# A change to a kernel

A Trainium2 kernel in Tile. Each change is traced through the code before it is run; then its result is given, and at the end why.

## The inputs

From the reference program:

~~~python
D_MODEL = 1024
BATCH = 1
SEQ = 256
DEPTH = 1
GLA_HEADS = 4
GLA_DK = 64
GLA_DV = 128
GLA_LOWRANK = 16
GLA_TAU = 16.0
GLA_CHUNK = 64
MOBA_HEADS = 8
MOBA_DH = 64
MOBA_BLOCK = 256
MOBA_TOPK = 3
MOBA_QCHUNK = 128
REL_BUCKETS = 32
REL_MAX_DIST = 128
MEM_LEN = 256
MEM_HEADS = 4
MEM_DH = 128
N_GROUPS = 4
EXPERTS_PER_GROUP = 8
N_EXPERTS = N_GROUPS * EXPERTS_PER_GROUP
TOPK_IN_GROUP = 2
D_EXPERT = 512
MOE_BLOCK = 128
EPS = 1e-6
GLA_QK = GLA_HEADS * GLA_DK
GLA_V = GLA_HEADS * GLA_DV
MOBA_W = MOBA_HEADS * MOBA_DH
MEM_W = MEM_HEADS * MEM_DH
IN_SPLITS = (GLA_QK, GLA_QK, GLA_V, GLA_V, GLA_LOWRANK, MOBA_W, MOBA_W, MOBA_W, D_MODEL, D_MODEL)
D_IN = sum(IN_SPLITS)
SPLIT_POINTS = tuple(sum(IN_SPLITS[:i + 1]) for i in range(len(IN_SPLITS) - 1))
DEPTH_2 = 2
DIFF_HEADS = 4
DIFF_HEAD_DIM = 64
DIFF_WIDTH = DIFF_HEADS * 2 * DIFF_HEAD_DIM
SB_HEADS = 8
SB_HEAD_DIM = 64
SB_WIDTH = SB_HEADS * SB_HEAD_DIM
IN_COLS = 3 * DIFF_WIDTH + 3 * SB_WIDTH + 2 * D_MODEL
def setup_inputs(seed=0):
    out = dict(first_inputs(seed))
    for name, value in second_inputs(seed + 1).items():
        if name != "x":
            out[name + "_2"] = value
    return out
def setup_inputs(seed=0):
    import zlib
    import numpy as np
    out = dict(_drawn_inputs(seed))
    spreads = {}
    factors = {'g_mem': 4.167,
     'g_cross': 3.888,
     'b_gate_2': 8.0,
     'diff_subln_2': 4.814,
     'norm_ffn_2': 3.074,
     'norm_final_2': 8.043,
     'g_moe': 3.242,
     'b_router_group': 8.0,
     'b_router_expert': 3.523}
    for name, (base, spread) in spreads.items():
        noise = np.random.default_rng([zlib.crc32(name.encode()), seed]).standard_normal(out[name].shape)
        drawn = base * np.exp(spread * noise) if base else spread * noise
        out[name] = __import__('jax').numpy.asarray(drawn.astype(out[name].dtype))
    for name, factor in factors.items():
        out[name] = (out[name] * factor).astype(out[name].dtype)
    return out
~~~

## The kernel

This version passes the check below. Parts that the changes do not touch are left out, as marked.

~~~python
import collections
import functools
import itertools
import math
from contextlib import ExitStack
import numpy as np
import concourse.bass as bass
import concourse.tile as tile
from concourse import mybir
from concourse._compat import with_exitstack
F32 = mybir.dt.float32
F32R = mybir.dt.float32r
I32 = mybir.dt.int32
AF = mybir.ActivationFunctionType
ALU = mybir.AluOpType
AX = mybir.AxisListType
P = 128
T = 256
NT = T // P
D = 1024
KD = D // P
KC = 2
RAW = 4
MOE_RAW = 15
LAG = 3
PAST = 12
E0_DOWN = 44
E0_FIRST = 3
OVER = 11
NATIVE = (3, 8, 13)
NATIVE_FROM = 3
NATIVE_TO = 13
NATIVE_END = ()
EPS = 1e-6
NEG = -1e30
BUCKET_FROM = [16, 19, 21, 24, 27, 31, 35, 40, 46, 52, 59, 67, 77, 87, 99, 113]
def _bucket(d):
    return d if d < 16 else 16 + sum(d >= b for b in BUCKET_FROM) - 1
def make_consts():
    i = np.arange(P)
    s, c = i[:, None], i[None, :]
    f = np.float32
    cols = {}
    cols["ident"] = (s == c).astype(f)
    cols["tri16"] = ((s <= c) & (s // 64 == c // 64)).astype(f) / f(16.0)
    cols["nlincl"] = -(s >= c).astype(f)
    cols["nones"] = -np.ones((P, P), f)
    cols["ones"] = np.ones((P, P), f)
    cols["before"] = (s < c).astype(f)
    cols["kltq"] = (s < c).astype(f)
    cneg = np.where(c <= s, 0.0, NEG).astype(f)
    cols["cneg"] = np.concatenate([np.zeros((P, P), f), cneg, cneg], 1)
    e, r = np.arange(64)[None, :] // 32, np.arange(64)[None, :] % 32
    cols["comb"] = ((s // 64 == e) & (s % 32 == r)).astype(f)
    cols["slots"] = np.broadcast_to(np.arange(32, dtype=f) - f(1000), (P, 32))
    cols["index"] = i.astype(f)[:, None]
    cols["down_from"] = np.broadcast_to(64 - np.arange(32, dtype=f), (P, 32))
    cols["order"] = np.broadcast_to(np.arange(32, dtype=f), (P, 32))
    oh = np.zeros((P, 384), f)
    for j in range(384):
        if j <= 255:
            oh[_bucket(255 - j), j] = 1.0
        else:
            oh[32, j] = NEG
    cols["bucket"] = oh
    inv = (10000.0 ** (-np.arange(0, 64, 2) / 64.0)).astype(f)
    ang = (np.arange(T, dtype=f)[:, None] * inv[None, :]).astype(f)
    cs, sn = np.cos(ang).astype(f), np.sin(ang).astype(f)
    cc = np.concatenate([cs, cs], 1)
    ss = np.concatenate([-sn, sn], 1)
    cols["cos"] = cc.reshape(NT, P, 64).transpose(1, 0, 2).reshape(P, NT * 64)
    cols["sin"] = ss.reshape(NT, P, 64).transpose(1, 0, 2).reshape(P, NT * 64)
    where, at = {}, 0
    for k in sum(GROUPS, ()):
        where[k] = (at, cols[k].shape[1])
        at += cols[k].shape[1]
    table = np.ascontiguousarray(np.concatenate([cols[k] for k in where], 1).astype(f))
    return table, where
GROUPS = (("ident", "ones", "before", "comb", "slots", "index", "down_from", "order"), ("tri16", "bucket"),
          ("cos", "sin", "cneg", "kltq", "nlincl", "nones"))
CONSTS, WHERE = make_consts()
@with_exitstack
def forward(ctx: ExitStack, tc: tile.TileContext, a: dict, out: bass.AP, dbg=None, upto=99):
    nc = tc.nc
    mm = nc.tensor.matmul
    const = ctx.enter_context(tc.tile_pool(name="const", bufs=1))
    big = ctx.enter_context(tc.tile_pool(name="big", bufs=1))
    wraw = ctx.enter_context(tc.tile_pool(name="wraw", bufs=RAW))
    whi = ctx.enter_context(tc.tile_pool(name="whi", bufs=4))
    wlo = ctx.enter_context(tc.tile_pool(name="wlo", bufs=4))
    tmp = ctx.enter_context(tc.tile_pool(name="tmp", bufs=2))
    gbp = ctx.enter_context(tc.tile_pool(name="gbp", bufs=1))
    sml = ctx.enter_context(tc.tile_pool(name="sml", bufs=3))
    psm = ctx.enter_context(tc.tile_pool(name="psm", bufs=4, space=bass.MemoryType.PSUM))
    pst = ctx.enter_context(tc.tile_pool(name="pst", bufs=2, space=bass.MemoryType.PSUM))
    psa = ctx.enter_context(tc.tile_pool(name="psa", bufs=2, space=bass.MemoryType.PSUM))
    dram = ctx.enter_context(tc.tile_pool(name="dram", bufs=1, space=bass.MemoryType.DRAM))
    def new(pool, shape, dt=F32, name="t", **kw):
        return pool.tile(shape, dt, name=name, tag=name, **kw)
    def bcast_rows(ap, n=P):
        return bass.AP(tensor=ap.tensor, offset=ap.offset, ap=[[0, n]] + [list(x) for x in ap.ap])
    x = new(big, [P, NT, D], name="x")
    ctab = {}
    def constants(pool, names, eng):
        first, end = WHERE[names[0]][0], sum(WHERE[names[-1]])
        v = new(pool, [P, end - first], name="c_" + names[0])
        eng.dma_start(out=v, in_=a["consts"][:, first:end])
        for k in names:
            ctab[k] = v[:, WHERE[k][0] - first:sum(WHERE[k]) - first]
    constants(const, GROUPS[0][:1], nc.scalar)
    for t in range(NT):
        nc.sync.dma_start(out=x[:, t], in_=a["x"][0, t * P:(t + 1) * P, :])
    cst = ctab.get
    ident = cst("ident")
    mhalf = new(const, [P, 8], name="mhalf")
    nc.vector.memset(mhalf, -0.5)
    def rstd_of(ss, n, dim, name):
        v = new(sml, [P, 8], name="v_" + name)
        nc.vector.tensor_scalar(v[:, :n], ss, 1.0 / dim, EPS, op0=ALU.mult, op1=ALU.add)
        r = new(sml, [P, 8], name="r_" + name)
        nc.gpsimd.tensor_tensor(r[:, :n], v[:, :n], mhalf[:, :n], op=ALU.pow)
        return r
    def gain(ap, pool=gbp, eng=nc.sync):
        g = new(pool, [P, D], name="gain")
        eng.dma_start(out=g, in_=bcast_rows(ap))
        return g
    def split(pool, shape, name):
        return new(pool, shape, F32R, name=name + "h"), new(pool, shape, F32R, name=name + "l")
    def free(ins):
        return ins
    def transpose_split(src, hi, lo, t, nk, scale=None, order=free):
        ps = new(pst, [P, 4, P], name="tp")
        for k in range(nk):
            order(nc.tensor.transpose(ps[:, k, :], src[:, k * P:(k + 1) * P], ident))
        h, l = hi[:, :, t * P:(t + 1) * P], lo[:, :, t * P:(t + 1) * P]
        if scale is None:
            order(nc.scalar.activation(h, ps[:, :nk], AF.Copy))
            order(nc.vector.tensor_sub(l, ps[:, :nk], h.bitcast(F32)))
        else:
            nc.scalar.activation(h, ps[:, :nk], AF.Copy, scale=scale)
            nc.vector.scalar_tensor_tensor(l, ps[:, :nk], scale, h.bitcast(F32), op0=ALU.mult, op1=ALU.subtract)
    def new_h(pool=big, pre="h"):
        return [split(pool, [P, 4, T], pre + n) for n in "AB"]
    def slices(*halves):
        return [(h[0][:, k], h[1][:, k]) for h in halves for k in range(h[0].shape[1])]
    class Norm:
        def __init__(self, g, pool=big, pre="h"):
            self.g, self.h = g, new_h(pool, pre)
            self.ss = new(sml, [P, 2, NT], name="ss" + pre)
        def feed(self, src, t, half, order=free):
            hs = slice(half * 512, half * 512 + 512)
            xg = new(tmp, [P, 512], name="xg")
            order(nc.vector.tensor_mul(xg, src, self.g[:, hs]))
            transpose_split(xg, *self.h[half], t, 4, order=order)
            sq = new(tmp, [P, 512], name="sq", bufs=1)
            order(nc.scalar.activation(sq, src, AF.Square, accum_out=self.ss[:, half, t:t + 1]))
        def done(self):
            s2 = new(sml, [P, NT], name="s2")
            nc.vector.tensor_add(s2, self.ss[:, 0], self.ss[:, 1])
            self.r = rstd_of(s2, NT, D, "n")
            self.xs = slices(*self.h)
            return self
        def scale(self, t):
            return self.r[:, t:t + 1]
    def norm_rows(src, g, out):
        ss = new(sml, [P, 1], name="ss")
        nc.scalar.activation(out, src, AF.Square, accum_out=ss)
        r = rstd_of(ss, 1, D, "n")
        nc.vector.scalar_tensor_tensor(out, src, r[:, 0:1], g, op0=ALU.mult, op1=ALU.mult)
    def scaled(dst, src, r, eng):
        if eng == "s":
            nc.scalar.activation(dst, src, AF.Copy, scale=r)
        else:
            nc.vector.tensor_scalar(dst, src, r, None, op0=ALU.mult)
    def keep(ins):
        return tc.keep_in_program_order(ins)
    def chunk(pool, tag, kc, n, dt=F32):
        v = new(pool, [P, KC, 512], dt, name=tag, **({"bufs": 2} if tag == "Y" else {}))
        return v if n == 512 else v.rearrange("p k n -> p (k n)")[:, 0:kc * n].rearrange("p (k n) -> p k n", n=n)
    def load(parts, kc, n, pool=wraw, tag="raw"):
        raw = chunk(pool, tag, kc, n)
        at = 0
        for src in parts:
            w = src.shape[1]
            nc.sync.dma_start(out=raw[:, :kc, at:at + w], in_=src.rearrange("(k p) n -> p k n", p=P))
            at += w
        return raw
    def high(raw, kc, n, order=free):
        h = chunk(whi, "wh", kc, n, F32R)
        order(nc.scalar.activation(h[:, :kc], raw[:, :kc], AF.Copy))
        return h
    def low(raw, h, kc, n, order=free):
        l = chunk(wlo, "wl", kc, n, F32R)
        order(nc.vector.tensor_sub(l[:, :kc], raw[:, :kc], h[:, :kc].bitcast(F32)))
        return l
    def halves(raw, kc, n, *order):
        h = high(raw, kc, n, *order)
        return h, low(raw, h, kc, n, *order)
    def wload(parts, kc, n):
        return halves(load(parts, kc, n), kc, n)
    def dense(xs, parts, n, evac, tail=1):
        nk = len(xs)
        ps = [new(psm, [P, 512], name="mm") for _ in range(NT)]
        step = KC if n == 512 else nk
        chunks = [(k0, min(step, nk - k0)) for k0 in range(0, nk, step)]
        def go(t, k0, kc, wh, wl):
            for i, (part, ww) in enumerate(((0, wh), (1, wh), (0, wl))):
                for k in range(kc):
                    mm(ps[t][:, :n], xs[k0 + k][part][:, t * P:(t + 1) * P], ww[:, k, :n],
                       start=(k0 == 0 and i == 0 and k == 0), stop=(k0 + kc == nk and i == 2 and k == kc - 1))
        held = []
# ... lines 212 to 222 left out
    def add_to_x(xs, W, then=None):
        for half in range(2):
            hs = slice(half * 512, (half + 1) * 512)
            def evac(t, ps):
                nc.vector.tensor_add(x[:, t, hs], x[:, t, hs], ps)
                if then:
                    then(x[:, t, hs], t, half)
            dense(xs, [W[:, hs]], 512, evac, tail=3 if half else 1)
    def dump(name, ap):
        if dbg is not None and name in dbg:
            nc.sync.dma_start(out=dbg[name], in_=ap)
    gmix = gain(a["g_mix"][0], eng=nc.gpsimd)
    nc.scalar.preload_act_table_set("natural_log_exp_and_others")
    n1 = Norm(gmix)
    for t in range(NT):
        for half in range(2):
# ... lines 239 to 242 left out
    mp = mix.enter_context(tc.tile_pool(name="mixp", bufs=1))
# ... lines 244 to 283 left out
    def evac(t, pp):
        qk = new(tmp, [P, 512], name="rows")
        scaled(qk, pp, n1.scale(t), "s")
        ps = new(pst, [P, 4, P], name="tp")
        for k in range(4):
            nc.tensor.transpose(ps[:, k, :], qk[:, k * P:(k + 1) * P], ident)
        ts = slice(t * P, (t + 1) * P)
        nc.vector.scalar_tensor_tensor(qe[:, :, ts], ps[:, 0:2], 0.125, qe[:, :, ts], op0=ALU.mult, op1=ALU.mult)
        nc.vector.tensor_mul(ke[:, :, ts], ke[:, :, ts], ps[:, 2:4])
        nc.vector.scalar_tensor_tensor(qi[:, :, ts], ps[:, 0:2], 0.125, qi[:, :, ts], op0=ALU.mult, op1=ALU.mult)
        nc.vector.tensor_mul(kd[:, :, ts], kd[:, :, ts], ps[:, 2:4])
# ... lines 295 to 304 left out
    bdram = dram.tile([8, 384], F32, name="bdram")
    nc.gpsimd.dma_start(out=bdram, in_=brow)
    rdram = dram.tile([P, 8 * 384], F32, name="rdram")
# ... lines 308 to 333 left out
    def rows_into(dst, nrm):
        return lambda t, ps: scaled(dst[:, t], ps, nrm.scale(t), "sv"[t])
# ... lines 336 to 356 left out
    def rows_T(dst, nrm, scale=1.0):
        def evac(t, pp):
            qm = new(tmp, [P, 512], name="rows")
            scaled(qm, pp, nrm.scale(t), "vs"[t])
            ps = new(pst, [P, 4, P], name="tp")
            for k in range(4):
                nc.tensor.transpose(ps[:, k, :], qm[:, k * P:(k + 1) * P], ident)
            nc.scalar.activation(dst[:, :, t * P:(t + 1) * P], ps, AF.Copy, scale=scale)
        return evac
# ... lines 366 to 388 left out
    for t in range(NT):
        nc.sync.dma_start(out=mem[:, t], in_=a["mem"][0, t * P:(t + 1) * P, :])
    nmem = Norm(gain(a["g_mem"]), mp, "m")
    for half in range(2):
        for t in range(NT):
            nmem.feed(mem[:, t, half * 512:half * 512 + 512], t, half)
    nmem.done()
    def softmax_scores(h, ps, qT, kT, rows, j):
        mm(ps[:, 0:256], qT[rows, j, P:2 * P], kT[rows, j, 0:256], start=True, stop=True)
        mm(ps[:, 256:384], qT[rows, j, 0:P], kT[rows, j, 0:P], start=True, stop=True)
# ... lines 399 to 409 left out
    def transpose_probs(p, pool):
        ps = new(pst, [P, 512], name="tp")
        for b in range(3):
            nc.tensor.transpose(ps[:, b * P:(b + 1) * P], p[:, b * P:(b + 1) * P], ident)
        pT = new(pool, [P, 3, P], name="pT", bufs=2)
        nc.any.tensor_copy(pT, ps[:, 0:384].rearrange("p (b q) -> p b q", b=3))
        return pT
# ... lines 417 to 426 left out
    for t in range(NT):
# ... lines 428 to 430 left out
        transpose_split(om, *omT, t, 4)
    kTc = new(big, [P, 4, T], name="kTc")
    vc = new(big, [P, NT, 512], name="vc")
    w_ckv = a["w_ckv"][0]
    dense(nmem.xs, [w_ckv[:, 0:512]], 512, rows_T(kTc, nmem))
    dense(nmem.xs, [w_ckv[:, 512:1024]], 512, rows_into(vc, nmem))
    rg = new(mp, [P, NT, 512], name="rg")
    dense(n1.xs, [w_in[:, 1024:1536]], 512, rows_into(rg, n1))
    zg = new(mp, [P, 2, NT, D], name="zg")
    def gates(nrm, zg, W, base, bias=None):
        for i in range(4):
            def evac(t, ps):
                dst = zg[:, i // 2, t, (i % 2) * 512:(i % 2) * 512 + 512]
                if bias is None:
                    scaled(dst, ps, nrm.scale(t), "s")
                else:
                    nc.vector.scalar_tensor_tensor(dst, ps, nrm.scale(t), bias[:, i * 512:(i + 1) * 512], op0=ALU.mult, op1=ALU.add)
            dense(nrm.xs, [W[:, base + 512 * i:base + 512 * (i + 1)]], 512, evac)
    def gate_tanh(zg):
        for i in range(2):
            nc.scalar.activation(zg[:, i], zg[:, i], AF.Tanh, scale=0.5)
    def merge(pool, zg, o1, o2, names, W1, W2, Wout, then):
        for half in range(2):
            hs = slice(half * 512, (half + 1) * 512)
            def evac(t, ps):
                nc.vector.scalar_tensor_tensor(zg[:, 0, t, hs], zg[:, 0, t, hs], 1.0, ps, op0=ALU.add, op1=ALU.mult)
            dense(slices(o1), [W1[:, hs]], 512, evac)
        halves = []
        for half in range(2):
# ... lines 460 to 462 left out
            def evac(t, ps):
                nc.vector.scalar_tensor_tensor(zg[:, 1, t, hs], zg[:, 1, t, hs], 1.0, ps, op0=ALU.add, op1=ALU.mult)
                nc.vector.tensor_add(zg[:, 0, t, hs], zg[:, 0, t, hs], zg[:, 1, t, hs])
                transpose_split(zg[:, 0, t, hs], *m, t, 4, scale=0.5)
            dense(slices(o2), [W2[:, hs]], 512, evac, tail=2 if half else 1)
        add_to_x(slices(*halves), Wout, then)
    gates(n1, zg, w_in, 3088)
    ogT = split(mp, [P, 4, T], "mA")
    for t in range(NT):
        th = new(mp, [P, 512], name="th", bufs=2)
        nc.scalar.activation(th, rg[:, t], AF.Tanh, scale=0.5)
        nc.vector.scalar_tensor_tensor(th, th, 1.0, rg[:, t], op0=ALU.add, op1=ALU.mult)
        nc.vector.tensor_mul(th, th, gglab)
        nc.vector.tensor_mul(og[:, t], og[:, t], th)
        transpose_split(og[:, t], *ogT, t, 4, scale=0.5)
    gate_tanh(zg)
    n2 = Norm(gain(a["g_cross"][0]))
    merge(mp, zg, ogT, omT, ("mA", "mB"), a["w_proj_gla"][0], a["w_proj_moba"][0], a["w_out"][0], n2.feed)
    n2.done()
    mix.close()
    rawstack = ExitStack()
    rowp = rawstack.enter_context(tc.tile_pool(name="rowp", bufs=1, reuse_waits="tile"))
    moeraw = rawstack.enter_context(tc.tile_pool(name="moeraw", bufs=MOE_RAW, reuse_waits="tile"))
    def finish():
        for t in range(NT):
            nc.sync.dma_start(out=out[0, t * P:(t + 1) * P, :], in_=x[:, t])
    if upto <= 1:
        return finish()
    with tc.tile_pool(name="crossp", bufs=1, reuse_waits="tile") as cp:
        qTc = new(cp, [P, 4, T], name="qTc")
        dense(n2.xs, [a["w_cq"][0]], 512, rows_T(qTc, n2, 128.0 ** -0.5), tail=2)
        oT = split(cp, [P, 4, T], "ocT")
        pm = []
        for h in range(4):
            ps = new(psm, [P, NT, T], name="mm")
            for t in range(NT):
                mm(ps[:, t], qTc[:, h, t * P:(t + 1) * P], kTc[:, h], start=True, stop=True)
            nm = new(sml, [P, NT], name="nm")
            nc.vector.tensor_reduce(nm, ps, axis=AX.X, op=ALU.max, negate=True)
            p = new(cp, [P, NT, T], name="pc", bufs=4)
            sm = new(sml, [P, NT], name="sm")
            for t in range(NT):
                nc.scalar.activation(p[:, t], ps[:, t], AF.Exp, bias=nm[:, t:t + 1], accum_out=sm[:, t:t + 1])
            rc = new(sml, [P, NT], name="rc")
            nc.vector.reciprocal(rc, sm)
            for t in range(NT):
                nc.vector.tensor_scalar(p[:, t], p[:, t], rc[:, t:t + 1], None, op0=ALU.mult)
            pm.append(p)
        for h in range(4):
            p = pm[h]
            pt = new(pst, [P, NT, T], name="tp")
            for b in range(2):
                for t in range(NT):
                    nc.tensor.transpose(pt[:, b, t * P:(t + 1) * P], p[:, t, b * P:(b + 1) * P], ident)
            pT = new(cp, [P, NT, T], name="pTc", bufs=2)
            nc.any.tensor_copy(pT, pt)
            po = new(psa, [P, 512], name="at")
            for b in range(2):
                mm(po[:, 0:T], vc[:, b, h * P:(h + 1) * P], pT[:, b], start=(b == 0), stop=(b == 1))
            nc.scalar.activation(oT[0][:, h], po[:, 0:T], AF.Copy)
            nc.vector.tensor_sub(oT[1][:, h], po[:, 0:T], oT[0][:, h].bitcast(F32))
        gmoe = gain(a["g_moe"][0])
        xgm = new(cp, [P, NT, D], name="xgm")
        ssm = new(sml, [P, 2, NT], name="ssm")
        hTf = [new(big, [P, 4, T], F32R, name=n).bitcast(F32) for n in ("hAh", "hBh")]
        pl = []
        def logits(t, half):
            for k in range(4 * half, 4 * half + 4):
                keep(mm(pl[t][:, 0:36], hTf[half][:, k % 4, t * P:(t + 1) * P], wr[:, k], start=(k == 0), stop=(k == KD - 1)))
        def feed_moe(src, t, half):
            hs = slice(half * 512, half * 512 + 512)
            if half and t == 0:
                pl.extend(new(psm, [P, 512], name="mm") for _ in range(NT))
                for i in range(NT):
                    logits(i, 0)
            nc.vector.tensor_mul(xgm[:, t, hs], src, gmoe[:, hs])
            ps = new(pst, [P, 4, P], name="tp")
            for k in range(4):
                keep(nc.tensor.transpose(ps[:, k, :], xgm[:, t, half * 512 + k * P:half * 512 + (k + 1) * P], ident))
            sq = new(tmp, [P, 512], name="sq", bufs=1)
            nc.scalar.activation(sq, src, AF.Square, accum_out=ssm[:, half, t:t + 1])
            nc.scalar.copy(hTf[half][:, :, t * P:(t + 1) * P], ps)
            if half and t:
                logits(0, 1)
        xr = new(rowp, [P, NT, D], name="xr")
        wr = new(rowp, [P, KD, 36], name="wr")
        nc.gpsimd.dma_start(out=wr[:, :, 0:4], in_=a["w_router_group"][0].rearrange("(k p) n -> p k n", p=P))
        nc.gpsimd.dma_start(out=wr[:, :, 4:36], in_=a["w_router_expert"][0].rearrange("(k p) n -> p k n", p=P))
        rb = new(rowp, [P, 36], name="rb")
        nc.gpsimd.dma_start(out=rb[:, 0:4], in_=bcast_rows(a["b_router_group"][0]))
        nc.gpsimd.dma_start(out=rb[:, 4:36], in_=bcast_rows(a["b_router_expert"][0]))
        add_to_x(slices(oT), a["w_co"][0], feed_moe)
        ss = new(sml, [P, NT], name="s2")
        nc.vector.tensor_add(ss, ssm[:, 0], ssm[:, 1])
        rm = rstd_of(ss, NT, D, "m")
        logits(1, 1)
        lg = new(rowp, [P, NT, 36], name="lg")
        for t in range(NT):
            nc.vector.scalar_tensor_tensor(lg[:, t], pl[t][:, 0:36], rm[:, t:t + 1], rb, op0=ALU.mult, op1=ALU.add)
        for t in range(NT):
            keep(nc.scalar.activation(xr[:, t], xgm[:, t], AF.Copy, scale=rm[:, t:t + 1]))
    if upto <= 2:
        return finish()
    moe = ExitStack()
    mp = moe.enter_context(tc.tile_pool(name="moep", bufs=1, reuse_waits="tile"))
    mp2 = moe.enter_context(tc.tile_pool(name="moep2", bufs=1, reuse_waits="tile"))
    shared = [(big, "hAl"), (big, "hAh"), (big, "hBh")] + [(wraw, "raw")] * RAW
    free = [(moeraw, "raw")] * MOE_RAW + [(big, n) for n in ("kTc", "vc", "hBl")] + [(gbp, "gain")]
    raws = itertools.chain(shared[3:] + free + shared[:1], [(mp, "Y")] * 2, shared[3:] + free + shared[:1], itertools.cycle(shared[3:] + free + shared[:3]))
    closing = []
    def nextraw():
        return next(v for v in raws if not closing or v[0] not in (big, gbp) or v[1] in ("kTc", "vc"))
    wg, wu, wd = a["w_exp_gate"][0], a["w_exp_up"][0], a["w_exp_down"][0]
    def product(lhs, W, nk):
        acc = [new(psa, [P, 512], name="at") for _ in range(NT)]
        for k0 in range(0, nk, KC):
            raw = load([W[k0 * P:(k0 + KC) * P, :]], KC, 512, *nextraw())
            for t in range(NT):
                for k in range(KC):
                    keep(mm(acc[t], lhs(k0 + k, t), raw[:, k], start=(k0 + k == 0), stop=(k0 + k == nk - 1)))
                yield
        return acc
    e0 = []
    def expert0():
        def rows(k, t):
            return hTf[k // 4][:, k % 4, t * P:(t + 1) * P]
        acc = yield from product(rows, wg[0], KD)
        yield
        h0 = new(mp, [P, NT, 512], name="Y", bufs=2)
        for t in range(NT):
            keep(nc.scalar.activation(h0[:, t], acc[t], AF.Sigmoid, scale=rm[:, t:t + 1]))
            keep(nc.vector.scalar_tensor_tensor(h0[:, t], acc[t], rm[:, t:t + 1], h0[:, t], op0=ALU.mult, op1=ALU.mult))
        acc = yield from product(rows, wu[0], KD)
        yield
        for t in range(NT):
            keep(nc.vector.scalar_tensor_tensor(h0[:, t], acc[t], rm[:, t:t + 1], h0[:, t], op0=ALU.mult, op1=ALU.mult))
        yield
        hT0 = new(mp, [P, 4, T], name="Y", bufs=2)
        for t in range(NT):
            ps = new(pst, [P, 4, P], name="tp")
            for k in range(4):
                keep(nc.tensor.transpose(ps[:, k, :], h0[:, t, k * P:(k + 1) * P], ident))
            keep(nc.scalar.copy(hT0[:, :, t * P:(t + 1) * P], ps))
        e0.append(hT0)
    def expert0_down():
        hT0 = e0[0]
        for half in range(2):
            hs = slice(half * 512, (half + 1) * 512)
            acc = yield from product(lambda k, t: hT0[:, k, t * P:(t + 1) * P], wd[0, :, hs], 4)
            for t in range(NT):
                keep(nc.vector.scalar_tensor_tensor(x[:, t, hs], acc[t], wt[:, t, 0:1], x[:, t, hs], op0=ALU.mult, op1=ALU.add))
    side = expert0()
    for _ in range(E0_FIRST):
        next(side)
    def s3(name, n):
        return new(mp, [P, NT, n], name=name)
    def b3(v, n):
        return v.to_broadcast([P, NT, n])
    counting = new(rowp, [P, 2, P], F32R, name="counting")
    before, ones = counting[:, 0], counting[:, 1]
    nc.gpsimd.tensor_copy(before, cst("before"))
    nc.gpsimd.tensor_copy(ones, cst("ones"))
    def each(v):
        return v.rearrange("p t (g o) -> p t g o", o=1).to_broadcast([P, NT, 4, 8])
    def by_group(v):
        return v.rearrange("p t (g e) -> p t g e", g=4)
    tt, stt = nc.vector.tensor_tensor, nc.vector.scalar_tensor_tensor
    order, down_from = cst("order"), cst("down_from")
    def first_max(v, n, name, op=ALU.is_equal):
        m, at, mi, oh = s3("m" + name, 1), s3("at" + name, n), s3("mi" + name, 1), s3("oh" + name, n)
        nc.vector.tensor_reduce(m, v, axis=AX.X, op=ALU.max)
        for t in range(NT):
            stt(at[:, t], v[:, t], m[:, t], down_from[:, 0:n], op0=ALU.is_equal, op1=ALU.mult)
        nc.vector.tensor_reduce(mi, at, axis=AX.X, op=ALU.max)
        keep(tt(oh, at, b3(mi, n), op=op))
        return m, oh
    gm, others = first_max(lg[:, :, 0:4], 4, "g", ALU.not_equal)
    em = s3("em", 32)
    stt(by_group(em), each(others), NEG, by_group(lg[:, :, 4:36]), op0=ALU.mult, op1=ALU.add)
    m1, oh1 = first_max(em, 32, "a")
    em2 = s3("em2", 32)
    stt(em2, oh1, -3e38, em, op0=ALU.mult, op1=ALU.add)
    m2, oh2 = first_max(em2, 32, "b")
    am = new(mp, [P, NT, 32], F32R, name="am")
    keep(tt(am, oh1, oh2, op=ALU.add))
    pk = new(psm, [P, NT, 32], name="mm")
    keep(mm(pk[:, 0], before, am[:, 0], start=True, stop=True))
    keep(mm(pk[:, 1], before, am[:, 1], start=True, stop=False))
    keep(mm(pk[:, 1], ones, am[:, 0], start=False, stop=True))
    key = s3("key", 32)
    keep(stt(key, am.bitcast(F32), -1000.0, pk, op0=ALU.mult, op1=ALU.add))
    xs2 = [new(mp, [P, KD, 3, 2, 32], F32R, name="xs%d" % i) for i in range(2)]
    hs2 = []
    for v in xs2:
        nc.gpsimd.memset(v[:, :, 1].bitcast(F32), 0.0)
    comb = cst("comb")
    slots = cst("slots")
    sels, Yg, sT = {}, {}, {}
    UNITS = [(1 + 2 * u, 2 + 2 * u) for u in range(7)] + [(15,)] + [(2 * u, 2 * u + 1) for u in range(8, 16)]
    last = len(UNITS) - 1
    agenda, clock = collections.defaultdict(list), [0]
    def at(n, fn, *args):
        if n <= 0:
            fn(*args)
        else:
            agenda[clock[0] + n].append((fn, args))
    def tick():
        clock[0] += 1
        for fn, args in agenda.pop(clock[0], ()):
            fn(*args)
    def flush():
        while agenda:
            tick()
    def select(u):
        n = sum(len(v) for v in UNITS[u:u + 2])
        e0 = UNITS[u][0]
        sel = sels[u] = new(mp2, [P, NT, 4, 32], name="sel")
        if n < 4:
            nc.gpsimd.memset(sel[:, :, n:], 0.0)
        keep(tt(sel[:, :, 0:n], key[:, :, e0:e0 + n].rearrange("p t (e o) -> p t e o", o=1).to_broadcast([P, NT, n, 32]),
                slots[:, None, None, :].to_broadcast([P, NT, n, 32]), op=ALU.is_equal))
    def take(u, k0):
        ps = new(pst, [P, 4, 2, 2, 32], name="tp")
        for k in range(4):
            for t in range(NT):
                keep(mm(ps[:, k].rearrange("p u e r -> p (u e r)"), xr[:, t, (k0 + k) * P:(k0 + k + 1) * P],
                        sels[u][:, t].rearrange("p e r -> p (e r)"), start=(t == 0), stop=(t == NT - 1)))
        return ps
    def put(k0, ps, units=(0, 1)):
        views = [(xs2[i][:, k0:k0 + 4, 0::2], ps[:, :, i]) for i in units]
        for v, src in views:
            keep(nc.scalar.copy(v[:, :, :, 0], src))
        for v, src in views:
            keep(tt(v[:, :, :, 1], src, v[:, :, :, 0].bitcast(F32), op=ALU.subtract))
    def gather(u, first, step, lag):
        select(u)
        for i in range(2):
            at(first + step * i, lambda k0: at(lag, put, k0, take(u, k0)), 4 * i)
# ... lines 701 to 723 left out
    wodram = dram.tile([16, T], F32, name="wodram")
    iddram = dram.tile([17], I32, name="iddram")
    def past_slots():
# ... lines 727 to 754 left out
        nc.gpsimd.dma_start(out=iddram.rearrange("(o n) -> o n", o=1), in_=ids)
    def parts(xf, e, nk, last, acc, W, col):
        def go(k0, *ww):
            for w in ww:
                for k in range(KC):
                    lhs = xf[:, k0 + k, e * 64:e * 64 + P]
                    keep(mm(acc, lhs.bitcast(F32) if len(ww) == 1 else lhs, w[:, k],
                            start=(e == 0 and k0 == 0 and w is ww[0] and k == 0),
                            stop=(e == last and k0 + KC == nk and w is ww[-1] and k == KC - 1)))
        return [(W[k0 * P:(k0 + KC) * P, col:col + 512], functools.partial(go, k0)) for k0 in range(0, nk, KC)]
    ahead, ready = collections.deque(), collections.deque()
    def stream(chunks, unit, native=NATIVE):
        for i, (src, go) in enumerate(chunks):
            if ready:
                go(*ready.popleft())
            else:
                raw = ahead.popleft() if ahead else load([src], KC, 512, *nextraw())
                go(*([raw] if i in native and NATIVE_FROM <= unit <= NATIVE_TO else halves(raw, KC, 512, keep)))
            tick()
    def flat(v):
        return v.rearrange("p k a b c -> p k (a b c)")
# ... lines 776 to 787 left out
        def turn():
            for t in range(NT):
                nc.tensor.transpose(ps[:, t * P:(t + 1) * P], selw[:, t].rearrange("p e d r -> p (e d r)"), ident)
            at(LAG, read)
        def read():
            sT[u] = new(mp, [P, T], name="selT", bufs=4)
            keep(nc.scalar.copy(sT[u], ps[:, 0:T]))
        at(2, turn)
    def up_chunks(u, G=None, U=None):
        return [c for e, x_ in enumerate(UNITS[u]) for acc, W in ((G, wg), (U, wu))
                for c in parts(flat(xs2[u % 2]), e, KD, len(UNITS[u]) - 1, acc, W[x_], 0)]
    def up(u):
        G, U = new(psm, [P, 512], name="mm"), new(psm, [P, 512], name="mm")
        at(2 if u else PAST, weights, u)
        stream(up_chunks(u, G, U), u)
        gu = [new(tmp, [P, 512], name="rows") for _ in range(2)]
        ps = new(psm, [P, 2, 4, 64], name="mm")
        def read(i, v):
            keep(nc.scalar.copy(gu[i], v))
            for k in range(4):
                keep(mm(ps[:, i, k], gu[i][:, k * P:(k + 1) * P], comb, start=True, stop=True))
        def hidden():
            if u < 2:
                hs2.append(new(mp, [P, 4, 3, 2, 32], F32R, name="hs%d" % u))
                nc.gpsimd.memset(hs2[u][:, :, 1].bitcast(F32), 0.0)
            hs = hs2[u % 2]
            hid = new(mp2, [P, 4, 64], name="hid")
            keep(nc.scalar.activation(hid, ps[:, 0], AF.Sigmoid))
            keep(nc.vector.tensor_mul(hid, hid, ps[:, 0]))
            keep(nc.vector.tensor_mul(hid, hid, ps[:, 1]))
            hv = hid.rearrange("p k (e r) -> p k e r", e=2)
            keep(nc.scalar.copy(hs[:, :, 0::2, 0], hv))
            keep(tt(hs[:, :, 0::2, 1], hv, hs[:, :, 0::2, 0].bitcast(F32), op=ALU.subtract))
        at(LAG - 4, read, 0, G)
        at(LAG, read, 1, U)
        at(LAG + 2, hidden)
    def down_chunks(u, Y=(None, None)):
        return [c for e, x_ in enumerate(UNITS[u]) for half in range(2)
                for c in parts(flat(hs2[u % 2]), e, 4, len(UNITS[u]) - 1, Y[half], wd[x_], half * 512)]
    def down(u):
        Y = [new(psa, [P, 512], name="at") for _ in range(2)]
        stream(down_chunks(u, Y), u)
        Yg[u] = new(mp, [P, 2, 512], name="Y", bufs=2)
        for half in range(2):
            at(LAG - 2 + 2 * half, lambda *v: keep(nc.scalar.copy(*v)), Yg[u][:, half], Y[half])
    def scatter(units, first, step, lag):
        def piece(t, half):
            hs = slice(half * 512, (half + 1) * 512)
            ps = new(pst, [P, 512], name="tp")
            for i, u in enumerate(units):
                mm(ps, sT[u][:, t * P:(t + 1) * P], Yg[u][:, half], start=(i == 0), stop=(i == len(units) - 1))
            at(lag, read, t, half, hs, ps)
        def read(t, half, hs, ps):
            keep(nc.vector.tensor_add(x[:, t, hs], x[:, t, hs], ps))
        for half in range(2):
            for t in range(NT):
                at(first + step * (2 * half + t), piece, t, half)
    def to_all(v):
        ps = new(pst, [P, 512], name="tp")
        keep(mm(ps, cst("ones")[0:1], v[0:1], start=True, stop=True))
        at(LAG, lambda: keep(nc.scalar.copy(v, ps)))
    def overflow():
        n = nc.values_load(ids[0:1, 16:17], min_val=0, max_val=15)
        hTo = [new(big, [P, 4, T], F32R, name=v).bitcast(F32) for v in ("hAh", "hBh")]
        hh = new(big, [P, 4, T], F32R, name="hAl").bitcast(F32)
        with tc.For_i(0, n, 1) as i:
            idt = new(mp, [1, 1], I32, name="idt")
            nc.sync.dma_start(out=idt, in_=iddram[bass.ds(i, 1)].rearrange("(o n) -> o n", o=1))
            for t in range(NT):
                for half in range(2):
                    hs = slice(half * 512, half * 512 + 512)
                    ps = new(pst, [P, 4, P], name="tp")
                    for k in range(4):
                        nc.tensor.transpose(ps[:, k, :], xr[:, t, half * 512 + k * P:half * 512 + (k + 1) * P], ident)
                    nc.scalar.copy(hTo[half][:, :, t * P:(t + 1) * P], ps)
            wot = new(mp, [P, NT], name="wot")
            nc.sync.dma_start(out=wot, in_=wodram[bass.ds(i, 1)].rearrange("o (t p) -> p (o t)", p=P))
            e = nc.values_load(idt[0:1, 0:1], min_val=0, max_val=31)
            for j in range(4):
                js = slice(j * P, (j + 1) * P)
                pg_, pu_ = new(psa, [P, 512], name="at"), new(psa, [P, 512], name="at")
                for ps, W in ((pg_, wg), (pu_, wu)):
                    ww = new(wraw, [P, KD, P], name="raw")
                    nc.sync.dma_start(out=ww, in_=W[bass.ds(e, 1), :, js].rearrange("o (k p) n -> p (o k) n", p=P))
                    for k in range(KD):
                        mm(ps[:, 0:T], ww[:, k], hTo[k // 4][:, k % 4], start=(k == 0), stop=(k == KD - 1))
                sg = new(tmp, [P, 512], name="rows")
                nc.scalar.activation(sg[:, 0:T], pg_[:, 0:T], AF.Sigmoid)
                nc.vector.tensor_mul(sg[:, 0:T], sg[:, 0:T], pg_[:, 0:T])
                nc.vector.tensor_mul(hh[:, j], sg[:, 0:T], pu_[:, 0:T])
            for half in range(2):
                hsl = slice(half * 512, (half + 1) * 512)
                py = [new(psa, [P, 512], name="at") for _ in range(NT)]
                for k0 in range(0, 4, KC):
                    ww = new(wraw, [P, KC, 512], name="raw")
                    nc.sync.dma_start(out=ww, in_=wd[bass.ds(e, 1), k0 * P:(k0 + KC) * P, hsl].rearrange("o (k p) n -> p (o k) n", p=P))
                    for t in range(NT):
                        for k in range(KC):
                            mm(py[t], hh[:, k0 + k, t * P:(t + 1) * P], ww[:, k], start=(k0 + k == 0), stop=(k0 + k == 3))
                for t in range(NT):
                    stt(x[:, t, hsl], py[t], wot[:, t:t + 1], x[:, t, hsl], op0=ALU.mult, op1=ALU.add)
    def spread(side, step=1):
        if next(side, at) is not at:
            at(step, spread, side, step)
    first = [load([src], KC, 512, *nextraw()) for src, _ in up_chunks(0)[:4]]
    firsth = [high(v, KC, 512, keep) for v in first]
    select(0)
    taken = [take(0, k0) for k0 in (0, 4)]
    for i in range(2):
        ready.append((firsth[i], low(first[i], firsth[i], KC, 512, keep)))
    for i in range(2):
        put(4 * i, taken[i], (0,))
    for i in range(2, 4):
        ready.append((firsth[i], low(first[i], firsth[i], KC, 512, keep)))
    for i in range(2):
        at(2, put, 4 * i, taken[i], (1,))
    at(LAG + 1, spread, shares())
    spread(side, 2)
    at(PAST, spread, past_slots(), LAG)
    at(E0_DOWN, spread, expert0_down())
    for u in range(last + 1):
        if u == last:
            closing.append(True)
            gf, g12 = new(gbp, [P, D], name="gain"), new(mp, [P, D], name="xs0")
            nc.gpsimd.dma_start(out=gf[0:1], in_=bcast_rows(a["g_final"], 1))
            nc.gpsimd.dma_start(out=g12[0:1], in_=bcast_rows(a["norm_attn_2"][0], 1))
            nc.gpsimd.tensor_tensor(g12[0:1], g12[0:1], gf[0:1], op=ALU.mult)
            for i, (v, half) in enumerate(itertools.product((gf, g12), range(2))):
                at(4 + 2 * i, to_all, v[:, half * 512:half * 512 + 512])
        up(u)
        if u == OVER:
            for (src, _), v in zip(down_chunks(u - 1) + up_chunks(u + 1), itertools.takewhile(lambda v: v not in shared, raws)):
                ahead.append(load([src], KC, 512, *v))
            overflow()
        if u % 2 and u < last:
            gather(u + 1, 1, 2, 3)
        if u:
            down(u - 1)
            if u % 2 == 0:
                scatter([u - 2, u - 1], LAG + 2, 3, 2)
    sums = [[new(psm, [P, 512], name="mm") for _ in range(NT)] for _ in range(2)]
    Y = [new(psa, [P, 512], name="at") for _ in range(2)]
    Yg[last] = new(mp, [P, 2, 512], name="Y", bufs=2)
    n3 = Norm(g12)
    ss2 = new(sml, [P, 2, NT], name="ss2")
    def hs(half):
        return slice(half * 512, half * 512 + 512)
    def add(t, half, u):
        lhs, rhs = (ident, x[:, t, hs(half)]) if u is None else (sT[u][:, t * P:(t + 1) * P], Yg[u][:, half])
        keep(mm(sums[half][t], lhs, rhs, start=(u is None), stop=(u == last)))
    def rows_out(half):
        keep(nc.scalar.copy(Yg[last][:, half], Y[half]))
    both = [(t, half) for half in range(2) for t in range(NT)]
    for i, v in enumerate(both):
        at(1 + i, add, *v, None)
        at(5 + i, add, *v, last - 1)
    at(5, rows_out, 0)
    chunks = down_chunks(last, Y)
    stream([chunks[i] for i in (0, 1, 4, 5, 2, 3, 6, 7)], NATIVE_TO, NATIVE_END)
    rows_out(1)
    flush()
    xg, tp = {}, {}
    def feed(v):
        t, half = v
        xg[v] = new(tmp, [P, 512], name="xg")
        keep(nc.vector.tensor_mul(xg[v], sums[half][t], g12[:, hs(half)]))
    def turn(v):
        tp[v] = new(pst, [P, 4, P], name="tp")
        for k in range(4):
            keep(nc.tensor.transpose(tp[v][:, k, :], xg[v][:, k * P:(k + 1) * P], ident))
    def place(v, part):
        t, half = v
        h, l = (w[:, :, t * P:(t + 1) * P] for w in n3.h[half])
        if part == 0:
            keep(nc.scalar.activation(h, tp[v], AF.Copy))
        else:
            keep(nc.vector.tensor_sub(l, tp[v], h.bitcast(F32)))
    def store(v):
        t, half = v
        keep(nc.scalar.copy(x[:, t, hs(half)], sums[half][t]))
    a0, a1, b0, b1 = both
    for v in (a0, a1):
        add(*v, last)
        store(v)
        feed(v)
    turn(a0)
    add(*b0, last)
    place(a0, 0)
    place(a0, 1)
    turn(a1)
    add(*b1, last)
    store(b0)
    feed(b0)
    place(a1, 0)
    place(a1, 1)
    turn(b0)
    store(b1)
    feed(b1)
    place(b0, 0)
    place(b0, 1)
    turn(b1)
    place(b1, 0)
    place(b1, 1)
    for t, half in both:
        sq = new(tmp, [P, 512], name="sq", bufs=1)
        nc.scalar.activation(sq, x[:, t, hs(half)], AF.Square, accum_out=n3.ss[:, half, t:t + 1])
    n3.done()
    for t, half in both:
        v = x[:, t, hs(half)]
        nc.vector.tensor_mul(v, v, gf[:, hs(half)])
        sq = new(tmp, [P, 512], name="sq", bufs=1)
        nc.scalar.activation(sq, v, AF.Square, accum_out=ss2[:, half, t:t + 1])
    s2 = new(sml, [P, NT], name="s2")
    nc.vector.tensor_add(s2, ss2[:, 0], ss2[:, 1])
    nc.vector.tensor_mul(s2, s2, n3.r[:, 0:NT])
    nc.vector.tensor_mul(s2, s2, n3.r[:, 0:NT])
    r2 = rstd_of(s2, NT, D, "f")
    for t in range(NT):
        nc.vector.tensor_scalar(x[:, t], x[:, t], n3.scale(t), None, op0=ALU.mult)
    r12 = new(sml, [P, 8], name="r12")
    nc.vector.tensor_mul(r12[:, 0:NT], n3.r[:, 0:NT], r2[:, 0:NT])
    n3.r = r12
    moe.close()
    rawstack.close()
    if upto <= 3:
        return finish()
    const2 = ctx.enter_context(tc.tile_pool(name="const2", bufs=1, reuse_waits="tile"))
    constants(const2, GROUPS[2], nc.gpsimd)
    ct, snt = cst("cos").rearrange("p (t d) -> p t d", t=NT), cst("sin").rearrange("p (t d) -> p t d", t=NT)
    cneg, kltq, nlincl, nones = cst("cneg"), cst("kltq"), cst("nlincl"), cst("nones")
    def heads8(v):
        return v.rearrange("p (h d) -> p h d", h=8)
    def layer(l, nrm, nxt):
        lam_init = 0.8 - 0.6 * math.exp(-0.3 * l)
        W = a["w_in_2"][l]
        tc.keep_in_program_order(nc.scalar.preload_act_table_set("natural_log_exp_and_others"))
        with tc.tile_pool(name="attp%d" % l, bufs=1, reuse_waits="tile") as ap:
            lp = new(ap, [P, 4, 64], name="lp")
            nc.gpsimd.dma_start(out=lp, in_=bcast_rows(a["diff_lambda_2"][l]))
            lq = new(ap, [P, 2, 64], name="lq")
            nc.vector.tensor_mul(lq, lp[:, 0::2], lp[:, 1::2])
            nlam = new(ap, [P, 2], name="nlam")
            nc.vector.tensor_reduce(nlam, lq, axis=AX.X, op=ALU.add)
            nc.scalar.activation(nlam, nlam, AF.Exp)
            nc.vector.tensor_sub(nlam[:, 0:1], nlam[:, 1:2], nlam[:, 0:1])
            nc.vector.tensor_scalar(nlam[:, 0:1], nlam[:, 0:1], -lam_init, None, op0=ALU.add)
            sub = new(ap, [P, P], name="sub")
            nc.gpsimd.dma_start(out=sub, in_=bcast_rows(a["diff_subln_2"][l]))
            nc.vector.tensor_scalar(sub, sub, 1.0 - lam_init, None, op0=ALU.mult)
            bg = new(ap, [P, 2 * D], name="bg")
            nc.gpsimd.dma_start(out=bg, in_=bcast_rows(a["b_gate_2"][l]))
            def to_T(src, dst, t, scale=1.0):
                ps = new(pst, [P, 4, P], name="tp")
                for k in range(4):
                    nc.tensor.transpose(ps[:, k, :], src[:, k * P:(k + 1) * P], ident)
                nc.scalar.activation(dst[:, :, t * P:(t + 1) * P], ps, AF.Copy, scale=scale)
            qkT = [new(ap, [P, 4, T], name=n) for n in ("dqT", "dkT")]
            for i in range(2):
                def evac(t, ps):
                    ra, rb_ = new(tmp, [P, 512], name="rows"), new(ap, [P, 512], name="th", bufs=2)
                    src, a8, b8, r = heads8(ps), heads8(ra), heads8(rb_), nrm.scale(t)
                    def times(o, v, c):
                        nc.vector.scalar_tensor_tensor(o, v, r, c.to_broadcast(list(o.shape)), op0=ALU.mult, op1=ALU.mult)
                    times(a8, src, ct[:, t:t + 1])
                    times(b8[:, :, 0:32], src[:, :, 32:64], snt[:, t:t + 1, 0:32])
                    times(b8[:, :, 32:64], src[:, :, 0:32], snt[:, t:t + 1, 32:64])
                    nc.vector.tensor_add(ra, ra, rb_)
                    to_T(ra, qkT[i], t, scale=0.125 if i == 0 else 1.0)
# ... lines 1056 to 1104 left out
            def diag(v):
                return v.rearrange("p (b q) -> p b q", b=3)[:, 0::2]
# ... lines 1107 to 1134 left out
            gate_tanh(zg)
            n5 = Norm(gain(a["norm_ffn_2"][l]))
            merge(ap, zg, odT, osT, ("odT", "osT"), a["w_o_diff_2"][l], a["w_o_sb_2"][l], a["w_out_2"][l], n5.feed)
            n5.done()
        Wf = a["w_ffn_in_2"][l]
        F = Wf.shape[1] // 2
        NF = F // P
        with tc.tile_pool(name="ffnp%d" % l, bufs=1, reuse_waits="tile") as fp:
            gT = split(fp, [P, NF, T], "gT")
            for b in range(F // 256):
                def evac(t, ps):
                    sg = new(tmp, [P, 512], name="rows")[:, 0:256]
                    r = n5.scale(t)
                    nc.scalar.activation(sg, ps[:, 0:256], AF.Sigmoid, scale=r)
                    nc.vector.scalar_tensor_tensor(sg, ps[:, 0:256], r, sg, op0=ALU.mult, op1=ALU.mult)
                    nc.vector.scalar_tensor_tensor(sg, ps[:, 256:512], r, sg, op0=ALU.mult, op1=ALU.mult)
                    transpose_split(sg, gT[0][:, 2 * b:2 * b + 2], gT[1][:, 2 * b:2 * b + 2], t, 2)
# ... lines 1152 to 1155 left out
        return n6.done() if n6 else None
    n4 = layer(0, n3, lambda: Norm(gain(a["norm_attn_2"][1])))
    if upto <= 4:
        return finish()
    class Last:
        def __init__(self):
            self.g = gain(a["norm_final_2"])
            self.ss = new(sml, [P, 2, NT], name="ssl")
        def feed(self, src, t, half):
            sq = new(tmp, [P, 512], name="sq", bufs=1)
            nc.scalar.activation(sq, src, AF.Square, accum_out=self.ss[:, half, t:t + 1])
            nc.vector.tensor_mul(src, src, self.g[:, half * 512:half * 512 + 512])
            if half:
                s2 = new(sml, [P, 1], name="sl2")
                nc.vector.tensor_add(s2, self.ss[:, 0, t:t + 1], self.ss[:, 1, t:t + 1])
                r = rstd_of(s2, 1, D, "l")
                nc.vector.tensor_scalar(x[:, t], x[:, t], r[:, 0:1], None, op0=ALU.mult)
                nc.sync.dma_start(out=out[0, t * P:(t + 1) * P, :], in_=x[:, t])
        def done(self):
            return None
    layer(1, n4, Last)
_INS = ['x', 'mem', 'g_mem', 'rel_bias', 'g_mix', 'w_in', 'w_alpha_up', 'b_alpha', 'g_gla_head', 'w_proj_gla',
# ... lines 1178 to 1181 left out
def kernel(**inputs):
# ... lines 1183 to 1186 left out
    for name in _INS + ["consts"]:
        v = CONSTS if name == "consts" else np.ascontiguousarray(inputs[name])
        arrays[f"in_{name}_dram"] = v
        args[name] = nc.dram_tensor(f"in_{name}_dram", v.shape, mybir.dt.from_np(v.dtype), kind="ExternalInput").ap()
    out = nc.dram_tensor("out_dram", (1, T, D), F32, kind="ExternalOutput").ap()
# ... lines 1192 to 1196 left out
~~~

## The check

Each version is built for the chip and then run in the instruction-level simulator with its race detector on. The run must end, and the outputs must be finite and agree with the reference within bounds. A version can fail by a data race, a semaphore race, a deadlock, NaN or inf, wrong values, a read of memory that it has not written, or a refusal by the build. The simulator fills memory that was never written with NaN and refuses most reads of bytes that still belong to an earlier tile. Tile gives a tile its slot at its first write; tiles of one tag take their slots in the order in which the code first writes them, while other ready work may be reordered; a deadlock over slots is found when the kernel is built.

## Change 1, to the kernel above

~~~diff
--- before.py
+++ after.py
@@ -27,9 +27,10 @@
 E0_DOWN = 44
 E0_FIRST = 3
 OVER = 11
+GAINS = 8
 NATIVE = (3, 8, 13)
 NATIVE_FROM = 3
-NATIVE_TO = 13
+NATIVE_TO = 12
 NATIVE_END = ()
 EPS = 1e-6
 NEG = -1e30
@@ -908,12 +909,13 @@
     for u in range(last + 1):
         if u == last:
             closing.append(True)
-            gf, g12 = new(gbp, [P, D], name="gain"), new(mp, [P, D], name="xs0")
+        if u == last - 1:
+            gf, g12 = new(gbp, [P, D], name="gain"), chunk(moeraw, "raw", KC, 512).rearrange("p k n -> p (k n)")
             nc.gpsimd.dma_start(out=gf[0:1], in_=bcast_rows(a["g_final"], 1))
             nc.gpsimd.dma_start(out=g12[0:1], in_=bcast_rows(a["norm_attn_2"][0], 1))
             nc.gpsimd.tensor_tensor(g12[0:1], g12[0:1], gf[0:1], op=ALU.mult)
             for i, (v, half) in enumerate(itertools.product((gf, g12), range(2))):
-                at(4 + 2 * i, to_all, v[:, half * 512:half * 512 + 512])
+                at(GAINS + 2 * i, to_all, v[:, half * 512:half * 512 + 512])
         up(u)
         if u == OVER:
             for (src, _), v in zip(down_chunks(u - 1) + up_chunks(u + 1), itertools.takewhile(lambda v: v not in shared, raws)):
@@ -941,11 +943,11 @@
     for i, v in enumerate(both):
         at(1 + i, add, *v, None)
         at(5 + i, add, *v, last - 1)
-    at(5, rows_out, 0)
     chunks = down_chunks(last, Y)
     stream([chunks[i] for i in (0, 1, 4, 5, 2, 3, 6, 7)], NATIVE_TO, NATIVE_END)
+    flush()
+    rows_out(0)
     rows_out(1)
-    flush()
     xg, tp = {}, {}
     def feed(v):
         t, half = v
~~~

### Trace

1. The diff, in order.
 - `GAINS = 8` is new. `NATIVE_TO` goes from 13 to 12, which touches only the `raw` or `halves` choice in `stream`.
 - `gf` (pool `gbp`, tag `gain`, bufs=1) and `g12` are created at `u == last - 1`. `g12` moves from `mp` tag `xs0` to `moeraw` tag `raw` (15 slots). `closing.append(True)` stays at `u == last`.
 - The `to_all` ticks become 8, 10, 12, 14.
 - `rows_out(0)` moves from tick 5 of the last stream to after `flush()`.

2. `NATIVE_TO`. Chunks 3, 8 and 13 of `up(13)` now pass through `halves`: ScalarE writes `wh`, VectorE writes `wl`, and `go` gets two operands, as for unit 2. The last call passes `NATIVE_TO` as unit with `NATIVE_END = ()`, so `i in native` is false either way. This closes.

3. `g12` shape. `chunk(moeraw, "raw", KC, 512)` returns [128, 2, 512], and the rearrange gives [128, 1024], i.e. 4096 bytes. The DMA writes row 0 of both gains, the GpSimd multiply reads those rows in SBUF, and `to_all` reads `v[0:1]` and then writes all 128 rows from PSUM through ScalarE. Every row is written before `feed` reads it, and all operands suit their engines.

4. `rows_out(0)`. `Y[0]` is complete when `stream` returns. The copy writes `Yg[last][:, 0]` before `add(*v, last)` reads it. The eight `add` calls fall at ticks 1 to 8 of an eight-chunk stream, so `flush` strands none. This closes.

5. Does anything claim the single `gain` slot after the earlier `gf`? `free` ends with `(gbp, "gain")`, and `nextraw` skips it only once `closing` is non-empty, which is still false throughout u = 14. The ring must be counted.
 - Prefix: 24 entries, 2 `Y`, 24 entries, so 50.
 - Cycle of 26: indices 0-3 `wraw`, 4-18 `moeraw`, 19 `kTc`, 20 `vc`, 21 `hBl`, 22 `gain`, 23-25 `hAl`, `hAh`, `hBh`.

6. Draws before u = 14. `UNITS` has 16 entries, with unit 7 single; a pair has 16 up chunks and 8 down chunks, the single 8 and 4.
 - Expert 0: 4 + 4 + 4 = 12.
 - `up(0)` to `up(13)`: 13·16 + 8 = 216, the four in `first` included.
 - `down(0)` to `down(12)`: 12·8 + 4 = 100.
 - At u = 11, `takewhile` begins after 12 + 184 + 76 = 272 draws, index (272 − 50) mod 26 = 14. It takes indices 14 to 22, nine loads, and discards `hAl` at 23: one extra draw. That lands exactly on the first shared entry, as `takewhile` must.
 Total 329, so u = 14 starts at (329 − 50) mod 26 = 19. `shares`, `weights` and `past_slots` are partly left out; no printed line of them draws from the ring.

7. The loads of `up(14)`: chunk 0 takes `kTc`, chunk 1 `vc`, chunk 2 `hBl`, chunk 3 `gain`. Even with a small miscount, the 24 draws of this iteration miss index 22 only if they start at 23 or 24.

8. Can chunk 3 get its slot? `gf` is first written by its DMA before `up(14)`, so it holds the only slot of `gain`. Its last reader is `nc.vector.tensor_mul(v, v, gf[:, hs(half)])` at the end. That `v` is x, stored from `sums`, which includes `add(t, half, last - 1)` reading `Yg[14]`. `Yg[14]` comes from `down(14)`, whose `hs2` comes from G and U of `up(14)`, whose matmuls need chunk 3. So chunk 3 waits for `gf`'s release, and the release waits for chunk 3. The dependency is in the data and holds on any schedule.

9. Before the change, `gf` came at u = 15: the index-22 load of u = 14 preceded it, and `closing` kept later draws off `gbp`. Moving only the gains opened the window.

10. `g12` in `moeraw`: it holds one of 15 slots to the end. With allocation from the free pool, 14 remain for rotation, so this alone forces no cycle; strict rotation would create another.

11. Forecast: the raw load of chunk 3 of `up(14)` and `gf` wait on each other over the one `gain` slot, and the build meets this cycle before any value is computed. No competing fault was found in the other hunks.

Verdict before the run: it deadlocks (chance of passing: 3 in 100).

### Result

The version deadlocked.

~~~text
DeadlockException: Deadlock detected!
Tile gain_6510 (needed by I-6511, InstDMACopy from kernel.py::186) is waiting for a slot of tag 'gain' (without tag= or offset=, a tile's tag is its name) of pool 'gbp' (bufs=1); all of that tag's slots are held by gain_6467.
Tile raw_6771 (needed by I-6772, InstDMACopy from kernel.py::186) is waiting for a slot of tag 'raw' (without tag= or offset=, a tile's tag is its name) of pool 'moeraw' (bufs=15); all of that tag's slots are held by raw_6468, raw_6599, raw_6611, raw_6622, raw_6634, raw_6645, raw_6665, raw_6676, raw_6686, raw_6701, raw_6711, raw_6727, raw_6737, raw_6747, raw_6760.
Tile raw_6808 (needed by I-6809, InstDMACopy from kernel.py::186) is waiting for a slot of tag 'raw' (without tag= or offset=, a tile's tag is its name) of pool 'wraw' (bufs=4); all of that tag's slots are held by raw_6554, raw_6566, raw_6576, raw_6588.
Tile kTc_7037 (needed by I-7038, InstDMACopy from kernel.py::186) is waiting for a slot of tag 'kTc' (without tag= or offset=, a tile's tag is its name) of pool 'big' (bufs=1); all of that tag's slots are held by kTc_6785.
Tile vc_7061 (needed by I-7062, InstDMACopy from kernel.py::186) is waiting for a slot of tag 'vc' (without tag= or offset=, a tile's tag is its name) of pool 'big' (bufs=1); all of that tag's slots are held by vc_6796.
If the tiles on a line above must be live at the same time, raise bufs= for their tag or give some of them another tag.
  line 1194, in kernel: with tile.TileContext(nc) as tc:
~~~

## Trying a fix

Steps 7 and 8 hold: gain_6510, written by `load` in I-6511, waits for the `gbp` slot held by gain_6467, which is `gf`. The repair must make `nextraw` skip `gbp` as soon as `gf` exists, so `closing` is set at `last - 1`.

~~~diff
--- before.py
+++ after.py
@@ -908,7 +908,6 @@
     at(E0_DOWN, spread, expert0_down())
     for u in range(last + 1):
-        if u == last:
+        if u == last - 1:
             closing.append(True)
-        if u == last - 1:
             gf, g12 = new(gbp, [P, D], name="gain"), chunk(moeraw, "raw", KC, 512).rearrange("p k n -> p (k n)")
             nc.gpsimd.dma_start(out=gf[0:1], in_=bcast_rows(a["g_final"], 1))
~~~

No raw load after the creation of `gf` can draw `gain`, so the cycle is gone. The 24 draws of u = 14 also skip the four h tiles, leaving `wraw`, `kTc`, `vc` and 14 `moeraw` slots, each freed by an earlier chunk. The early `to_all` calls use `tp` at ticks 8 to 14 and release it three ticks later, so two slots suffice. The left-out lines of `weights` and a hidden ordering fault remain a modest risk. Chance of passing: 88 in 100.

The patched version passed the check.

The run confirms that `gf` and the ring no longer meet in `gain`; the patched version was not run on a chip. It cures the cycle, but the loads of the iteration `u == 14`, those of `up(14)` and `down(13)`, give up `gain` and four h tiles, which narrows their room to run ahead; `gf` alone needed only the first. "The repair must make `nextraw` skip `gbp`" is too strong: a place for `gf` outside `gbp` would also cure it.

## Why change 1 failed

The rule is that a tile keeps its slot until its last access, read or write, finishes, which for `gf` is its last reader; the message names the holder and the code shows that reader. A load ring may therefore not draw a one-slot pool while its slot is held by a tile whose last reader waits for that load's result. Before the change two things kept this: `gf` was first written after the loads of `up(14)` and `down(13)`, and `closing`, set in the same branch that created it, kept the later loads off `gbp`.

On a chip. The build stops while the instructions are being ordered, so no program exists and nothing reaches a chip.

The trace in hindsight. The forecast was right, and steps 6 to 8 decided it. The message's ids agree with the count: fifteen `moeraw` tiles, raw_6599 to raw_6771, come before kTc_6785, and the ring then goes from vc_6796 to raw_6808, skipping `hBl`, `gain`, `hAl`, `hAh` and `hBh` as closing requires.

Step 2 is incomplete: `down(13)` also streams with unit 13, so its chunk 3 passes through `halves` now as well, which has no part in the fault. Step 6 rested on the partly unprinted `shares`, `weights` and `past_slots` drawing nothing, and the ids support that. Step 10 left open whether `g12` in `moeraw` would block the ring; the patched version keeps it there and passes, so with the `gain` conflict gone it does not. The `NATIVE_TO` and `rows_out` edits stand in the patched version too.

To carry over. When a long-lived tile is created earlier in a pool that a rotating load list also uses, count which list entry each load draws between the new creation point and the filter that excludes that pool. Then check whether the tile's last reader depends on one of those loads.
